# A change to a kernel

A Trainium2 kernel in raw Bass. Each change is traced through the code before it is run; then its result is given, and at the end why.

## The inputs

From the reference program:

~~~python
D_MODEL = 1024
BATCH = 1
SEQ = 512
DEPTH = 1
CONV_CH = D_MODEL
CONV_WIDTH = 31
HEAD_DIM = 64
N_Q_HEADS = 16
N_KV_HEADS = 2
GROUP = N_Q_HEADS // N_KV_HEADS
ATTN_W = N_Q_HEADS * HEAD_DIM
KV_W = N_KV_HEADS * HEAD_DIM
WINDOW = 128
BLOCK = 128
ROPE_THETA = 10000.0
PEER_HEADS = 8
N_KEYS = 128
N_EXPERTS = N_KEYS * N_KEYS
PEER_DKEY = 256
PEER_DHALF = PEER_DKEY // 2
PEER_TOPK = 16
PEER_CHUNK = 128
IN_COLS = 2 * CONV_CH + ATTN_W + 2 * KV_W + 2 * D_MODEL
EPS = 1e-6
NEG = -1e30
PLE_DIM = 256
D_FF = 2816
GLA_HEADS = 4
GLA_DK = 128
GLA_DV = 256
GLA_LOWRANK = 16
GLA_TAU = 16.0
GLA_CHUNK = 64
DSA_HEADS = 8
DSA_LATENT = 128
IDX_HEADS = 8
IDX_DIM = 64
TOPK_MAX = 256
Q_BLOCK = 128
REL_BUCKETS = 32
REL_MAX_DIST = 128
D_IN = sum(IN_SIZES)
_drawn_inputs = setup_inputs
def setup_inputs(seed=0):
    out = dict(first_inputs(seed))
    for name, value in second_inputs(seed + 1).items():
        if name != "x":
            out[name + "_2"] = value
    return out
def setup_inputs(seed=0):
    import zlib
    import numpy as np
    out = dict(_drawn_inputs(seed))
    spreads = {}
    factors = {'norm1_g': 4.358,
     'b_in': 5.183,
     'conv_b': 5.337,
     'conv_ln_g': 4.688,
     'conv_ln_b': 8.0,
     'attn_sinks': 8.0,
     'norm2_g': 5.932,
     'gla_alpha_b_2': 4.569,
     'gla_out_norm_2': 3.973,
     'ckv_norm_2': 6.699,
     'ffn2_norm_2': 3.331,
     'ple_norm_2': 6.674}
    for name, (base, spread) in spreads.items():
        noise = np.random.default_rng([zlib.crc32(name.encode()), seed]).standard_normal(out[name].shape)
        drawn = base * np.exp(spread * noise) if base else spread * noise
        out[name] = __import__('jax').numpy.asarray(drawn.astype(out[name].dtype))
    for name, factor in factors.items():
        out[name] = (out[name] * factor).astype(out[name].dtype)
    return out
~~~

## The kernel

This version passes the check below. Parts that the changes do not touch are left out, as marked.

~~~python
from contextlib import ExitStack
import numpy as np
import concourse.bass as bass
from concourse import mybir
F32 = mybir.dt.float32
BF16 = mybir.dt.bfloat16
F32R = mybir.dt.float32r
I32 = mybir.dt.int32
U32 = mybir.dt.uint32
ALU = mybir.AluOpType
ACT = mybir.ActivationFunctionType
AX = mybir.AxisListType
P = 128
S = 512
D = 1024
KT = D // P
NB = S // P
# ... lines 18 to 25 stand in the diff
SEL = 128
EPS = 1e-6
NEG = -1e30
TAKEN = -3e38
RING = 4
THREE = ((0, 0), (0, 1), (1, 0))
TWO_PI = 6.283185307179586
# ... lines 33 to 41 stand in the diff
    ("f2_in", 44), ("f2_out", 22), ("ple_proj", 2), ("ple_gate", 8),
]
START = {}
SLOTS = 0
for _name, _k in STREAM:
    START[_name] = SLOTS
    SLOTS += _k
WHOLE = {"gates", "misc", "ik", "iq", "dkv", "wide2", "gla_out", "ple_proj"}
# ... lines 50 to 66 left out
SQ = {"ident": 0, "mean": 128, "rot": 256, "iota": 384}
def tiles_of(slot):
    return slot.rearrange("p (k c) -> p k c", k=KT)
def view(ap, *dims):
    return bass.AP(tensor=ap.tensor, offset=ap.offset, ap=[ap.ap[0], *[list(d) for d in dims]])
def after(e, sem, n):
    if n > 0:
        e.wait_ge(sem, n)
def build(nc, a, out):
    ctx = ExitStack()
    def sb(c, name, shape, dt=F32):
        return c.enter_context(nc.sbuf_tensor(name, shape, dt))
    def sem(name):
        return ctx.enter_context(nc.semaphore("s_" + name))
    def sems(prefix, *names):
        return [sem(prefix + x) for x in names]
    def pair(c, shape, plain, rounded):
        with ExitStack() as here:
            x = sb(here, plain, shape, F32)
        return x, sb(c, rounded, shape, F32R)
    X = sb(ctx, "x_res", [P, KT, S])
    with ExitStack() as _a:
        H = sb(_a, "h_norm", [P, KT, S])
    with ExitStack() as _a:
        Hh = sb(_a, "h_norm_hi", [P, KT, S], F32R)
    Hl = sb(ctx, "h_low", [P, KT, S], F32R)
# ... lines 93 to 95 left out
    norm_sq = sb(ctx, "norm_sq", [P, 2, S])
    norm_r = sb(ctx, "norm_r", [P, S])
    root_warm = sb(ctx, "root_warm", [P, 1])
    PS = ctx.enter_context(nc.psum_tensor("ps", [P, 8, 512], F32))
    ident = sq[:, SQ["ident"]:SQ["ident"] + P]
    mean = sq[:, SQ["mean"]:SQ["mean"] + P]
    rot = sq[:, SQ["rot"]:SQ["rot"] + P]
    iota = sq[:, SQ["iota"]:SQ["iota"] + P]
    def c_(name, i=0):
        return cst[:, COL[name] + i:COL[name] + i + 1]
    arrive = [sem(f"slot{r}") for r in range(RING)]
    slot_done = sem("slot_done")
    s_hi, s_lo = sem("slot_hi"), sem("slot_lo")
    s_const, s_out = sem("const"), sem("out")
    CONST_IN = 48
    s_phase = sem("phase")
    n_sq, n_mm, n_root, n_inv, n_np, n_nh, n_h = sems(
# ... lines 113 to 119 left out
    def slot_hi(e, parts, n, buffers):
        after(e, slot_done, n - buffers + 1)
        e.wait_ge(arrive[n % RING], 16 * (n // RING + 1))
        e.activation(parts[:, n % buffers, 0, :], ring[:, n % RING, :], ACT.Copy).then_inc(s_hi, 1)
    def slot_lo(e, parts, n, buffers):
        e.wait_ge(s_hi, ORDINAL[n] + 1)
        e.tensor_tensor(parts[:, n % buffers, 1, :], ring[:, n % RING, :],
                        parts[:, n % buffers, 0, :].bitcast(F32), ALU.subtract).then_inc(s_lo, 1)
    def slot_parts(e, parts, n, buffers):
        e.wait_ge(s_lo, ORDINAL[n] + 1)
        return [parts[:, n % buffers, v, :] for v in range(2)]
    def slot_tiles(e, parts, n, buffers):
        return [tiles_of(x) for x in slot_parts(e, parts, n, buffers)]
    def product3(e, psum, w2, k, x2, start, stop):
        for v, (wv, xv) in enumerate(THREE):
            mm = e.matmul(psum, w2[wv][:, k, :], x2[xv], start=start and v == 0, stop=stop and v == 2)
        return mm
    def norm_root_act(e, i, ready=None):
        e.activation(root_warm[:, :], c_("one"), ACT.Sqrt)
        for k in range(KT):
            if ready:
                e.wait_ge(ready[0], ready[1] + k + 1)
            after(e, n_mm, KT * i + k - 1 if k >= 2 else KT * i)
# ... lines 143 to 154 stand in the diff
        e.reciprocal(norm_r[:, :], norm_r[:, :]).then_inc(n_inv, 1)
        e.wait_ge(n_inv, i + 1)
    def normed_row(e, row, k, gain):
        return e.scalar_tensor_tensor(out=row, in0=X[:, k, :], scalar=c_(gain, k), in1=norm_r[:, :],
                                      op0=ALU.mult, op1=ALU.mult)
    def norm_whole_dve(e, gain, dst):
        for k in range(KT):
            normed_row(e, dst[:, k, :], k, gain).then_inc(n_h, 1)
    def norm_parts_act(e, j, high, t):
        for k in range(KT):
            e.wait_ge(n_np, KT * j + k + 1)
            e.activation(high[:, k, :], t[:, k % t.shape[1], :], ACT.Copy).then_inc(n_nh, 1)
    def norm_parts_dve(e, j, gain, high, low, t, late=1):
        for k in range(KT + late):
            if k < KT:
                normed_row(e, t[:, k % t.shape[1], :], k, gain).then_inc(n_np, 1)
            if k >= late:
                m_ = k - late
                e.wait_ge(n_nh, KT * j + m_ + 1)
                e.tensor_tensor(low[:, m_, :], t[:, m_ % t.shape[1], :],
                                high[:, m_, :].bitcast(F32), ALU.subtract).then_inc(n_h, 1)
    def stream_sp(e):
        e.dma_start(cst[:, :], a["cols"]).then_inc(s_const, 16)
        e.dma_start(X[:, :, :], a["xT"].rearrange("(k p) s -> p k s", p=P)).then_inc(s_const, 16)
# ... lines 179 to 185 stand in the diff
    U = sb(m, "conv_in", [P, KT, TAPS - 1 + S])
    Y, Y_lo = pair(m, [P, KT, S], "conv_out", "conv_out_lo")
    Q, Q_lo = pair(m, [P, KT, S], "q_raw", "m1_merged_lo")
    with ExitStack() as last:
        O_lo = sb(last, "attn_lo", [P, KT, S], F32R)
    with ExitStack() as first:
        xh, xl = [sb(first, "m1_x_" + v, [P, KT, S], F32R) for v in ("hi", "lo")]
        w1 = sb(first, "m1_slots", [P, 2, 2, D], F32R)
# ... lines 194 to 203 left out
    Sb = sb(m, "scores", [P, 2, NB, 2 * P])
# ... lines 205 to 213 left out
    m1_in, m1_pos, m1_zero, m1_ang, m1_trig = sems("m1_", "in", "positions", "zero", "angles", "trig")
    g1_gate, g1_done, q_out = sems("m1_", "glu_gate", "glu_done", "q_out")
    k_out, k_rot, k_cos, k_done, v_done = sems("m1_", "k_out", "k_rot", "k_cos", "k_done", "v_done")
    (at_rot, at_cos, at_qr, at_sc, at_max, at_ex, at_tr, at_pt, at_pv, at_on, at_ot, at_oe,
     at_gate) = sems("at_", "rot", "qcos", "qr", "scores", "max", "exp", "trans", "probsT", "pv",
                     "norm", "oT", "o_out", "gate")
    m1_ao, m1_gated, m1_sg, m1_zh, m1_zl, m1_merged, m1_added = sems(
        "m1_", "attn_out", "attn_gated", "sigmoid", "rhs_hi", "rhs_lo", "merged", "added")
    ln_in, ln_mu, ln_xc, ln_sq, ln_mm, ln_root, ln_g, ln_silu = sems(
# ... lines 223 to 227 left out
    def mixer1_pe(e):
        e.wait_ge(s_const, CONST_IN)
        norm_root_pe(e, 0)
        for p in range(KT):
            for j in range(2):
                w2 = slot_tiles(e, w1, n_glu + 2 * p + j, 2)
                after(e, g1_done, p - 1)
                for k in range(KT):
                    if p == 0 and j == 0:
                        e.wait_ge(n_h, k + 1)
# ... lines 238 to 241 left out
        for t in range(KT):
            w2 = slot_tiles(e, w1, n_q + t, 2)
# ... lines 244 to 247 left out
        e.wait_ge(q_out, KT)
        for j in range(2):
            w2 = slot_tiles(e, w1, n_kv + j, 2)
# ... lines 251 to 253 left out
        w2 = slot_tiles(e, w1, n_kv + 2, 2)
# ... lines 255 to 303 left out
        for t in range(KT):
            w2 = slot_tiles(e, w1b, n_ao + t, 2)
# ... lines 306 to 321 left out
        for t in range(KT):
            w2 = slot_tiles(e, w1b, n_co + t, 2)
# ... lines 324 to 330 left out
        for t in range(KT):
            w2 = slot_tiles(e, w1b, n_wo + t, 2)
# ... lines 333 to 342 left out
    def mixer1_act(e):
# ... lines 344 to 369 left out
        def gate(t, j):
            e.wait_ge(slot_done, n_g + 2 * t + j + 1)
            e.activation(G[:, 2 * t + j, :], PS[:, 7, :], ACT.Identity, bias=c_("b_gates", 2 * t + j))\
                .then_inc(at_gate, 1)
# ... lines 374 to 408 left out
        e.activation(ra[:, :], PS[:, 6, :], ACT.Sqrt, bias=c_("eps")).then_inc(ln_root, 1)
        for c in range(KT):
            e.wait_ge(ln_g, c + 1)
            e.activation(Y[:, c, :], Y[:, c, :], ACT.Silu, bias=c_("ln_b", c)).then_inc(ln_silu, 1)
            e.wait_ge(ln_silu, c + 1)
            e.activation(z_hi[:, c, :], Y[:, c, :], ACT.Copy).then_inc(m1_zh, 1)
# ... lines 415 to 451 left out
    def mixer1_dve(e):
# ... lines 453 to 496 left out
        e.tensor_tensor(V[:, 1:, :], PS[:, 2, :].rearrange("p (n c) -> p n c", n=NB),
                        view(bv[:, :], [0, NB], [1, P]), ALU.add).then_inc(v_done, 1)
# ... lines 499 to 509 left out
        for g, t, b in HEAD_TILES:
# ... lines 511 to 515 left out
            e.tensor_tensor(qr[:, b, :], ra[:, :], rb[:, :], ALU.add).then_inc(at_qr, 1)
# ... lines 517 to 531 left out
            for h in range(2):
# ... lines 533 to 541 left out
                e.tensor_tensor(osb[:, :, h * HD:(h + 1) * HD],
                                PS[:, 3 if h else 6, 0:NB * HD].rearrange("p (n c) -> p n c", n=NB),
                                view(st[:, h, 5, :], [1, NB], [0, HD]), ALU.mult).then_inc(at_on, 1)
# ... lines 545 to 548 left out
        for c in range(KT):
            e.tensor_tensor(Y[:, c, :], Y[:, c, :], PS[:, 5, :], ALU.subtract).then_inc(ln_xc, 1)
# ... lines 551 to 556 left out
        for t in range(KT):
# ... lines 558 to 563 left out
            e.tensor_copy(q_hi[:, t, :], Q[:, t, :])
            e.drain()
            e.tensor_tensor(Q_lo[:, t, :], Q[:, t, :], q_hi[:, t, :].bitcast(F32), ALU.subtract)\
                .then_inc(m1_merged, 1)
        for t in range(KT):
            e.wait_ge(slot_done, n_wo + t + 1)
            e.scalar_tensor_tensor(out=X[:, t, :], in0=PS[:, t % 4, :], scalar=1.0, in1=X[:, t, :],
                                   op0=ALU.mult, op1=ALU.add).then_inc(m1_added, 1)
# ... lines 572 to 582 stand in the diff
        work = sb(sc, "scores_left", [P, 8, NKEY])
        cand = sb(sc, "sums", [P, NB, TOPK * TOPK])
        cand2 = sb(sc, "sums_left", [P, NB, TOPK * TOPK])
        with ExitStack() as only_norm:
            p_normed = sb(only_norm, "normed", [P, 4, S])
        eq_a, eq_b = [sb(sc, x_ + "_hot", [P, NB * TOPK, TOPK], BF16) for x_ in ("row", "col")]
        T = sb(sc, "picks", [P, 3, NB, PH * TOPK])
        top = sb(sc, "top", [P, 8, TOPK])
        idx = sb(sc, "top_index", [P, 8, TOPK], U32)
        idxf = sb(sc, "top_index_f", [P, 8, TOPK], BF16)
        best = sb(sc, "best", [P, NB, TOPK])
# ... lines 594 to 774 stand in the diff
            e.drain()
            for c in range(n):
                e.max_index(index[:, c, 0:8], vals[:, c, 0:8], values(c))
                ins = e.match_replace(left[:, c, :], vals[:, c, 0:8], values(c), TAKEN)
            if taken:
                ins.then_inc(taken, 1)
            e.drain()
# ... lines 782 to 787 left out
        for h in range(PH):
            ks = slice(h * TOPK, (h + 1) * TOPK)
            e.drain()
            e.wait_ge(p_sc, 2 * h + 2)
# ... lines 792 to 815 left out
        e.drain()
        e.tensor_tensor(g2, g2, view(gsum[:, :], [1, NB * PH], [0, TOPK]), ALU.subtract).then_inc(t_gx, 1)
        e.wait_ge(t_ge, 1)
        e.tensor_reduce(gsum[:, :], g2, AX.X, ALU.add)
        e.drain()
        e.reciprocal(gsum[:, :], gsum[:, :])
        e.drain()
# ... lines 823 to 887 stand in the diff
            self.i, self.j = (3, 2) if n == 1 else (5, 4)
            self.n0, self.nd = START[f"f{n}_in"], START[f"f{n}_out"]
            with ExitStack() as c:
                self.F = [sb(c, f"ffn{n}_hidden_{v}", [P, FT, S], F32R) for v in ("hi", "lo")]
# ... lines 892 to 905 stand in the diff
                    mm = product3(e, PS[:, 2 * (p % 2) + j, :], w2, k, (Hh[:, k, :], f.low[:, k, :]),
# ... lines 907 to 917 stand in the diff
            mm.then_inc(slot_done, 1)
        norm_root_pe(e, f.i + 1)
        stage_end(e, 1 + 2 * f.n)
    def ffn_act(e, f):
        for n in range(2):
            slot_hi(e, f.parts, f.n0 + n, RING)
        norm_parts_act(e, f.j, Hh, f.tmp)
# ... lines 925 to 936 stand in the diff
            slot_lo(e, f.parts, n, RING)
        stage_end(e, 1 + 2 * f.n)
    def ffn_dve(e, f):
        norm_parts_dve(e, f.j, f"ffn{f.n}_n", Hh, f.low, f.tmp)
# ... lines 941 to 947 stand in the diff
            e.drain()
            e.tensor_tensor(f.F[1][:, p, :], t, f.F[0][:, p, :].bitcast(F32), ALU.subtract)\
# ... lines 950 to 956 stand in the diff
                                   op0=ALU.mult, op1=ALU.add).then_inc(f.added, 1)
        norm_root_dve(e, f.i + 1)
        stage_end(e, 1 + 2 * f.n)
    m = ExitStack()
    qk = sb(m, "gla_qk", [P, 2 * GH, S])
    with ExitStack() as last:
        w3b = sb(last, "m2_last_slots", [P, 2, 2, D], F32R)
# ... lines 964 to 1001 left out
    LO = [0, P, 3 * P, 6 * P, 10 * P]
    bias = sb(m, "bias_by_distance", [P, DH, S])
    qs = sb(m, "dq_static", [P, S])
    BS = sb(m, "bias_and_selection", [P, 10 * P])
    L = sb(m, "dsa_logits", [P, 10 * P])
# ... lines 1007 to 1015 left out
    b_mm, b_row, b_in, b_dram = sems("bias_", "product", "rows", "in", "dram")
    m2_in, m2_hd, m2_qk, m2_v, m2_decay, m2_wide = sems("m2_", "in", "evac", "qk", "v", "decay", "wide")
    c_root, c_sq, c_mm, c_nd, c_turn, c_tok = sems(
        "ckv_", "root", "square", "mean", "normed", "turned", "tokens")
    i_al, i_alo, i_ax, i_dot, i_rel, i_acc = sems(
        "ix_", "alpha", "alpha_out", "log", "dots", "relu", "sum")
    (l_b, l_d, l_e, l_q, l_k, l_s, l_p, l_el, l_kd, l_kt, l_ko, l_kv, l_st, l_o, l_or, l_on, l_ot,
     l_oo) = sems("gla_", "b", "diff", "exp", "q", "k", "scores", "picked", "el", "kd", "kdT",
                  "kd_out", "kv", "state", "o", "root", "o_norm", "oT", "o_out")
    s_bias, s_turn = sems("bias_", "tiles", "turned")
    s_silu, s_og, s_sg, s_y, s_mg, s_ad = sems(
        "m2_", "silu", "o_gated", "sigmoid", "gla_out", "merged", "added")
    (d_qs, d_bs, d_lg, d_l, d_nm, d_ex, d_nrm, d_tr, d_pt, d_pv, d_o, d_hi, d_lo) = sems(
# ... lines 1029 to 1034 left out
    def mixer2_pe(e):
# ... lines 1036 to 1057 left out
        e.matmul(PS[:, 7, :], mean, norm_sq[:, 0, :], start=True, stop=True).then_inc(c_mm, 1)
# ... lines 1059 to 1064 left out
        e.wait_ge(n_h, KT * 4 + KT)
        for x, (n, h) in enumerate(COMBOS):
            if x % 3 == 0:
                t = x // 3
                w2 = slot_tiles(e, w3, n_qk + t, 2)
# ... lines 1070 to 1084 left out
        for c in range(2):
            for kp in range(4):
                n_ = n_gv + 4 * c + kp
                w2 = [x.rearrange("p (k c) -> p k c", k=2) for x in slot_parts(e, w3, n_, 2)]
# ... lines 1089 to 1171 left out
        for t in range(KT):
            w2 = slot_tiles(e, w3b, n_do + t, 2)
# ... lines 1174 to 1180 left out
        for t in range(KT):
            w2 = slot_tiles(e, w3b, n_mo + t, 2)
# ... lines 1183 to 1192 left out
    def mixer2_act(e):
# ... lines 1194 to 1210 left out
        for h in range(GH):
            e.wait_ge(i_al, h + 1)
            ins = e.activation(la[:, h, :], PS[:, h, :], ACT.Identity, bias=c_("alpha_b", h))
# ... lines 1214 to 1237 left out
        e.activation(ex, ex, ACT.Exp, scale=-1.0)
        e.drain()
        e.activation(ex, ex, ACT.Ln, bias=c_("one")).then_inc(i_ax, 1)
# ... lines 1241 to 1247 left out
        def gate(h, r):
            e.wait_ge(slot_done, n_wide + 8 * h + r + 1)
            e.activation(wide[:, 8 * h + r, :], PS[:, 6 + r % 2, :], ACT.Copy).then_inc(m2_wide, 1)
# ... lines 1251 to 1281 left out
        for h in range(DH):
            e.wait_ge(d_nm, h + 1)
            for n in range(NB):
                seg = L[:, LO[n]:LO[n + 1]]
                ins = e.activation(seg, seg, ACT.Exp, bias=dst_[:, 0, n:n + 1], accum_out=dst_[:, 1, n:n + 1])
# ... lines 1287 to 1300 left out
    def mixer2_pool(e):
# ... lines 1302 to 1315 left out
        for h in range(DH):
# ... lines 1317 to 1321 left out
            for n in range(NB):
                ins = e.tensor_tensor(BS[:, LO[n]:LO[n + 1]], bias[:, h, 384 - n * P:512],
# ... lines 1324 to 1331 left out
    def mixer2_dve(e):
# ... lines 1333 to 1353 left out
        for _ in range(SEL // 8):
# ... lines 1355 to 1374 left out
        for h in range(GH):
# ... lines 1376 to 1416 left out
            for n in range(1, NB - 1):
                e.drain()
                ins = e.scalar_tensor_tensor(
# ... lines 1420 to 1425 left out
            for n in range(NB):
                ins = e.tensor_scalar(ot[:, n, :], PS[:, 4 + n // 2, (n % 2) * GDV:(n % 2 + 1) * GDV],
# ... lines 1428 to 1437 left out
        for h in range(DH):
            e.tensor_copy(bias[:, h, :], view(staged[h][:, S - 1:S], [-1, S])).then_inc(s_turn, 1)
        e.drain()
        for h in range(DH):
# ... lines 1442 to 1444 left out
            for n in range(NB):
                ins = e.scalar_tensor_tensor(
                    out=L[:, LO[n]:LO[n + 1]], in0=PS[:, LB[n], OFF[n]:OFF[n] + (n + 1) * P],
                    scalar=P ** -0.5, in1=BS[:, LO[n]:LO[n + 1]], op0=ALU.mult, op1=ALU.add)
            ins.then_inc(d_l, 1)
            e.drain()
            for n in range(NB):
                ins = e.tensor_reduce(dst_[:, 0, n:n + 1], L[:, LO[n]:LO[n + 1]], AX.X, ALU.max, negate=True)
            ins.then_inc(d_nm, 1)
# ... lines 1454 to 1457 left out
            for n in range(NB):
                seg = L[:, LO[n]:LO[n + 1]]
                ins = e.tensor_scalar(seg, seg, dst_[:, 2, n:n + 1], None, ALU.mult)
            ins.then_inc(d_nrm, 1)
# ... lines 1462 to 1474 left out
        for t in range(KT):
            e.wait_ge(slot_done, n_mo + t + 1)
            e.scalar_tensor_tensor(out=X[:, t, :], in0=PS[:, t % 4, :], scalar=1.0, in1=X[:, t, :],
                                   op0=ALU.mult, op1=ALU.add).then_inc(s_ad, 1)
# ... lines 1479 to 1488 left out
    e_in, e_pp, e_gate, e_added = sems("ple_", "in", "proj", "gate", "out")
    npj, npg = START["ple_proj"], START["ple_gate"]
    def ple_pe(e):
# ... lines 1492 to 1502 left out
        for t in range(KT):
            w2 = slot_tiles(e, w4, npg + t, RING)
            after(e, e_gate, t - 3)
            for k in range(KT):
                if t == 0:
                    e.wait_ge(n_h, KT * 6 + k + 1)
# ... lines 1509 to 1511 left out
    def ple_act(e):
        e.dma_start(pT_[:, :, :], a["pT"].rearrange("(k p) s -> p k s", p=P)).then_inc(e_in, 16)
        for t in range(KT):
            e.wait_ge(slot_done, npj + t // 4 + 1)
            e.activation(pp[:, t, :], PS[:, t % 7, :], ACT.Copy).then_inc(e_pp, 1)
# ... lines 1517 to 1528 left out
    def ple_dve(e):
        norm_parts_dve(e, 5, "ple_n", Hh, l_lo, l_normed)
        e.drain()
        for t in range(KT):
# ... lines 1533 to 1536 left out
            e.tensor_tensor(X[:, t, :], X[:, t, :], gt[:, t, :], ALU.add).then_inc(e_added, 1)
        norm_root_dve(e, 7)
        norm_whole_dve(e, "final2", H)
    with nc.Block() as block:
        @block.sync
        def _(e):
            stream_sp(e)
            e.wait_ge(n_h, 8 * KT)
# ... lines 1545 to 1547 left out
        def _(e):
# ... lines 1549 to 1555 left out
        def _(e):
# ... lines 1557 to 1563 left out
        def _(e):
# ... lines 1565 to 1571 left out
        def _(e):
# ... lines 1573 to 1584 left out
def stream_parts(i):
    w_in = i["w_in"][0]
    val, gate, q, k, v, gates = (w_in[:, s:e] for s, e in (
        (0, 1024), (1024, 2048), (2048, 3072), (3072, 3200), (3200, 3328), (3328, 5376)))
    yield "glu", np.stack([tiles(gate), tiles(val)], 1).reshape(16, P, D)
    yield "q", tiles(q)
    yield "kv", tiles(np.concatenate([k[:, :64], k[:, :64], k[:, 64:], k[:, 64:], v], 1))
    yield "gates", tiles(gates)
    yield "attn_o", tiles(i["w_attn_o"][0])
    yield "conv_out", tiles(i["w_conv_out"][0])
# ... lines 1595 to 1606 stand in the diff
        yield f"f{n}_in", np.stack([tiles(w[:, :FT * P]), tiles(w[:, FT * P:])], 1).reshape(-1, P, D)
        yield f"f{n}_out", i[f"ffn{n}_w_out_2"][0].reshape(FT, P, D)
    w = i["mix_w_in_2"][0]
    at = np.cumsum([0, 512, 512, 1024, 1024, 16, 1024, 128, 512, 64, 8, 2048])
    gq, gk, gv, gr, ga, dq, dkv, iq, ik, iw, gates = (w[:, s:e] for s, e in zip(at[:-1], at[1:]))
    yield "misc", tiles(np.concatenate([ga, iw, np.zeros((D, P - 24), np.float32)], 1))
    yield "ik", tiles(np.concatenate([ik, ik], 1))
    yield "iq", tiles(iq)
# ... lines 1615 to 1623 left out
def level_masks():
    s_, t_ = np.arange(P)[:, None], np.arange(P)[None]
# ... lines 1626 to 1691 left out
~~~

## The check

Each version is built for the chip and then run in the instruction-level simulator with its race detector on. The run must end, and the outputs must be finite and agree with the reference within bounds. A version can fail by a data race, a semaphore race, a deadlock, NaN or inf, wrong values, a read of memory that it has not written, or a refusal by the build. The simulator fills memory that was never written with NaN and refuses most reads of bytes that still belong to an earlier tile. The race detector takes semaphore waits and drains, with what follows from them, as order. Queue order serves between TensorE's matmuls and transposes, except in the row-tile case below; on another engine it does not order a compute instruction's write after an earlier compute instruction's read, whatever the distance. It also counts as data races, when nothing orders them, two engines on one PSUM bank and 32-partition quadrant, reads included; two matmuls from different row tiles of one tiling mode into one bank and quadrant; and two Pool instructions in which different Q7 cores both read or both write the same 16 partitions, the cores being counted from each operand's start partition. A wait on an engine's compute instruction covers its earlier compute instructions. Most reads of SBUF or PSUM bytes last written under another tensor's name are refused, padding included.

## Change 1, to the kernel above

~~~diff
--- before.py
+++ after.py
@@ -18,8 +18,9 @@
 TAPS = 31
 HEADS, HD = 16, 64
 PH, NKEY, TOPK = 8, 128, 16
-NQ = 8
-JQ = NKEY // NQ
+UH = 4
+WT, WBLK = 4, 64
+HOTS, GBUF = 4, 3
 FT = 2816 // P
 GH, GDV = 4, 256
 DH = 8
@@ -33,9 +34,7 @@
 MAGIC = 12582912.0
 STREAM = [
     ("glu", 16), ("q", 8), ("kv", 3), ("gates", 16), ("attn_o", 8), ("conv_out", 8), ("w_out", 8),
-    ("peer_q_u0", 32), ("u1", 16),
-    *[(f"{kind}{q_ + 2 * (kind == 'u')}", 16) for q_ in range(6) for kind in "vu"],
-    ("v6", 16), ("v7", 16),
+    ("peer_heads", 48), ("peer_u", 96), ("peer_v", 128),
     ("f1_in", 44), ("f1_out", 22),
     ("misc", 1), ("ik", 1), ("iq", 4), ("dkv", 1), ("gqk", 8), ("gv", 8), ("wide2", 32),
     ("gla_out", 8), ("dsa_out", 8), ("mix_out", 8),
@@ -143,12 +142,12 @@
             e.activation(norm_sq[:, k % 2, :], X[:, k, :], ACT.Square).then_inc(n_sq, 1)
         e.wait_ge(n_mm, KT * i + KT)
         after(e, n_h, KT * i)
-        e.activation(norm_r[:, :], PS[:, 0 if i in (4, 6) else 7, :], ACT.Sqrt, bias=c_("eps"))\
+        e.activation(norm_r[:, :], PS[:, 0 if i in (2, 4, 6) else 7, :], ACT.Sqrt, bias=c_("eps"))\
             .then_inc(n_root, 1)
     def norm_root_pe(e, i):
         for k in range(KT):
             e.wait_ge(n_sq, KT * i + k + 1)
-            e.matmul(PS[:, 0 if i in (4, 6) else 7, :], mean, norm_sq[:, k % 2, :], start=k == 0,
+            e.matmul(PS[:, 0 if i in (2, 4, 6) else 7, :], mean, norm_sq[:, k % 2, :], start=k == 0,
                      stop=k == KT - 1).then_inc(n_mm, 1)
     def norm_root_dve(e, i):
         e.wait_ge(n_root, i + 1)
@@ -179,7 +178,11 @@
         e.dma_start(sq[:, :], a["squares"]).then_inc(s_const, 16)
         for n in range(SLOTS):
             after(e, slot_done, n - RING + 1)
+            if START["peer_v"] <= n < START["f1_in"]:
+                peer_sp_back(e, n - START["peer_v"])
             e.dma_start(ring[:, n % RING, :], a["stream"][n]).then_inc(arrive[n % RING], 16)
+            if 4 <= n - START["peer_heads"] < len(BEFORE_V) + 4:
+                peer_sp_out(e, n - START["peer_heads"] - 4)
     m = ExitStack()
     with ExitStack() as last:
         q_hi = sb(last, "m1_merged_hi", [P, KT, S], F32R)
@@ -572,11 +575,14 @@
         norm_root_dve(e, 1)
         stage_end(e, 1)
     m = ExitStack()
-    p_lo = sb(m, "peer_x_lo", [P, KT, S], F32R)
-    A, A_lo = pair(m, [P, 2 * JQ, S], "experts", "experts_lo")
+    w2p = sb(m, "peer_slots", [P, 2, 2, D], F32R)
     TT = sb(m, "picks_T", [P, 2, S])
-    gate_row = norm_r
-    w2p = sb(m, "peer_slots", [P, 2, 2, D], F32R)
+    gate_parts = sb(m, "gate_parts", [P, 3, S])
+    gate_bf = sb(m, "gate_bf16", [P, S], BF16)
+    iota_b = sb(m, "iota_bf16", [P, P], BF16)
+    hot_1 = sb(m, "key1_one_hot", [P, HOTS, WT, P], BF16)
+    hot_2 = sb(m, "gate_at_key2", [P, HOTS, WT, 3, P], BF16)
+    A = sb(m, "experts", [P, 2, 2, S])
     with ExitStack() as sc:
         keysT = sb(sc, "sub_keys_T", [P, 2 * PH, NKEY])
         qh = sb(sc, "peer_q", [P, 2, S])
@@ -594,181 +600,162 @@
         pos = sb(sc, "best_pos", [P, NB, TOPK], U32)
         pa, pb = sb(sc, "pos_row", [P, NB, TOPK], U32), sb(sc, "pos_col", [P, NB, TOPK], U32)
         gsum = sb(sc, "gate_sum", [P, NB * PH])
-    gp = sb(m, "gate_parts", [P, 3, S], BF16)
-    iota_b = sb(m, "iota_bf16", [P, P], BF16)
-    hot_i = sb(m, "key1_one_hot", [P, 2, 16, P], BF16)
-    hot_e = sb(m, "key2_one_hot", [P, 16, JQ], BF16)
-    hot_j = sb(m, "gate_at_key2", [P, 2, 16, 3, JQ], BF16)
-    two_w = sb(m, "gate_sum_of_parts", [P, 16, JQ])
-    G_hi = sb(m, "gated_hi", [P, JQ, S], F32R)
+    with ExitStack() as sc:
+        W_out = sb(sc, "gates_by_key", [P, 2, NKEY, WBLK])
+    with ExitStack() as sc:
+        W_in = sb(sc, "gates_back", [P, 2, S // WBLK, 4, WBLK])
+        A_in = sb(sc, "experts_back", [P, 2, 2, S])
+        GV = sb(sc, "gated", [P, 2, S])
+        G_hi, G_lo = [sb(sc, "gated_" + x_, [P, GBUF, S], F32R) for x_ in ("hi", "lo")]
     m.close()
     g2 = T[:, 2, :, :].rearrange("p n (h k) -> p (n h) k", k=TOPK)
-    GROUPS = S // 16
-    p_keys, p_q, p_sc, p_top, p_u = sems("peer_", "keys", "q_out", "scores", "top", "u_out")
+    gate_row = norm_r
+    W_dram = nc.dram_tensor("gates_dram", (NKEY // 4, P, S // WBLK, 4, WBLK), F32, kind="Internal").ap()
+    A_dram = nc.dram_tensor("experts_dram", (NKEY // 2, P, 2, S), F32, kind="Internal").ap()
+    p_keys, p_ev, p_sc, p_top = sems("peer_", "keys", "evacuated", "scores", "top")
     t_gx, t_ge, t_tab, t_tt, t_tabT = sems("gate_", "shifted", "exp", "table", "turned", "table_T")
-    x_hot, x_w, x_g, x_ve, x_gh, x_gl = sems(
-        "w_", "one_hot", "product", "gated", "v_out", "gated_hi", "gated_lo")
-    n_pq = START["peer_q_u0"]
-    def w_groups(kind, q0):
-        out_ = [[] for _ in range(16)]
-        if (kind, q0) == ("u", 1):
-            per, g0, quarter = 2, 0, 0
-        elif (kind, q0) == ("v", 6):
-            per, g0, quarter = 2, 0, 7
-        elif (kind, q0) == ("v", 7):
-            return out_
-        elif kind == "v":
-            per, g0, quarter = 1, 0, q0 + 1
-        else:
-            per, g0, quarter = 1, GROUPS // 2, q0 - 1
-        early = kind == "u" or q0 == 6
-        for s_ in range(16):
-            if early and s_ == 15:
-                continue
-            for t in range(2 * per if early and s_ == 14 else per):
-                out_[s_].append((quarter, g0 + per * s_ + t))
-        return out_
-    WINDOWS = [("u", 1)]
-    for _q in range(6):
-        WINDOWS += [("v", _q), ("u", _q + 2)]
-    WINDOWS += [("v", 6), ("v", 7)]
+    w_hot, w_mm, w_ev = sems("w_", "one_hot", "product", "evacuated")
+    w_out = [sem(f"w_out{i}") for i in range(2)]
+    w_in = [sem(f"w_in{i}") for i in range(2)]
+    a_out = [sem(f"experts_out{i}") for i in range(2)]
+    a_in = [sem(f"experts_in{i}") for i in range(2)]
+    v_g, v_hi, v_lo, v_out, v_add = sems("v_", "gated", "gated_hi", "gated_lo", "out", "added")
+    n_p, n_v = START["peer_heads"], START["peer_v"]
+    BEFORE_V = []
+    for _h in range(PH):
+        BEFORE_V += [("q", 2 * _h), ("q", 2 * _h + 1)] + [("u", UH * _h + _j) for _j in range(UH)]
+    BEFORE_V += [("u", _j) for _j in range(UH * PH, NKEY)]
+    TURN = UH * PH + 2
+    GROUPS = S // WT
+    PER = WBLK // WT
+    def groups_after(j):
+        first, last = TURN + 1, NKEY - 8
+        if not first <= j <= last:
+            return range(0)
+        n = last - first + 1
+        return range(GROUPS * (j - first) // n, GROUPS * (j - first + 1) // n)
     def peer_pe(e):
         e.wait_ge(p_keys, 16)
-        for h in range(PH):
-            for c in range(2):
-                w2 = slot_tiles(e, w2p, n_pq + 4 * h + c, 2)
-                after(e, p_q, 2 * h)
-                for k in range(KT):
-                    if h == 0 and c == 0:
-                        e.wait_ge(n_h, KT + k + 1)
-                    mm = product3(e, PS[:, c, :], w2, k, (Hh[:, k, :], p_lo[:, k, :]), k == 0, k == KT - 1)
-                mm.then_inc(slot_done, 1)
-            for c in range(2):
-                e.wait_ge(p_q, 2 * h + c + 1)
+        for i, (kind, j) in enumerate(BEFORE_V):
+            if kind == "u" and j == TURN:
+                e.wait_ge(t_tab, 1)
+                for v in range(3):
+                    for n in range(NB):
+                        mm = e.transpose(PS[:, 4 + v, n * P:(n + 1) * P], T[:, v, n, :], ident)
+                    mm.then_inc(t_tt, 1)
+            w2 = slot_tiles(e, w2p, n_p + i, 2)
+            after(e, p_ev, i - 1)
+            for k in range(KT):
+                if i == 0:
+                    e.wait_ge(n_h, KT + k + 1)
+                mm = product3(e, PS[:, i % 2, :], w2, k, (Hh[:, k, :], Hl[:, k, :]), k == 0, k == KT - 1)
+            mm.then_inc(slot_done, 1)
+            if kind == "u" and j < UH * PH and j % UH == 0:
+                h = j // UH
                 after(e, p_top, h)
-                for n in range(NB):
-                    mm = e.matmul(PS[:, 2 + c, n * P:(n + 1) * P], qh[:, c, n * P:(n + 1) * P],
-                                  keysT[:, 2 * h + c, :], start=True, stop=True)
-                mm.then_inc(p_sc, 1)
-                w2 = slot_tiles(e, w2p, n_pq + 4 * h + 2 + c, 2)
-                after(e, p_u, 2 * h)
-                for k in range(KT):
-                    mm = product3(e, PS[:, 4 + c, :], w2, k, (Hh[:, k, :], p_lo[:, k, :]), k == 0,
-                                  k == KT - 1)
-                mm.then_inc(slot_done, 1)
-        e.wait_ge(t_tab, 1)
-        e.wait_ge(p_q, 2 * PH)
-        for v in range(3):
-            for n in range(NB):
-                mm = e.transpose(PS[:, v, n * P:(n + 1) * P], T[:, v, n, :], ident)
-            mm.then_inc(t_tt, 1)
-        e.wait_ge(t_tabT, 3)
-        def u_slot(q0, s_):
-            w2 = slot_tiles(e, w2p, START[f"u{q0}"] + s_, 2)
-            after(e, p_u, JQ * q0 + s_ - 1)
-            for k in range(KT):
-                mm = product3(e, PS[:, 4 + s_ % 2, :], w2, k, (Hh[:, k, :], p_lo[:, k, :]), k == 0,
-                              k == KT - 1)
+                for c in range(2):
+                    e.wait_ge(p_ev, i - 1 + c)
+                    for n in range(NB):
+                        mm = e.matmul(PS[:, 2 + c, n * P:(n + 1) * P], qh[:, c, n * P:(n + 1) * P],
+                                      keysT[:, 2 * h + c, :], start=True, stop=True)
+                    mm.then_inc(p_sc, 1)
+            if kind == "u":
+                for g in groups_after(j):
+                    if g == 0:
+                        e.wait_ge(t_tabT, 3)
+                    after(e, w_ev, g - 3)
+                    e.wait_ge(w_hot, g + 1)
+                    for t in range(WT):
+                        for v in range(3):
+                            mm = e.matmul(PS[:, 4 + g % 4, t * P:(t + 1) * P], hot_1[:, g % HOTS, t, :],
+                                          hot_2[:, g % HOTS, t, v, :], start=v == 0, stop=v == 2)
+                    mm.then_inc(w_mm, 1)
+        for j in range(NKEY):
+            w2 = slot_parts(e, w2p, n_v + j, 2)
+            e.wait_ge(v_lo, j + 1)
+            g_ = (G_hi[:, j % GBUF, :], G_lo[:, j % GBUF, :])
+            for d in (2, 3, 4, 5, 6, 7, 0, 1) if j == 0 else range(KT):
+                if j == 0 and d == 4:
+                    e.wait_ge(w_ev, GROUPS)
+                if j == 0 and d == 0:
+                    e.wait_ge(p_ev, len(BEFORE_V))
+                for y, (wv, xv) in enumerate(THREE):
+                    mm = e.matmul(PS[:, d, :], w2[wv][:, d * P:(d + 1) * P], g_[xv],
+                                  start=j == 0 and y == 0, stop=j == NKEY - 1 and y == 2)
+                if j == NKEY - 1 and d < KT - 1:
+                    mm.then_inc(v_out, 1)
             mm.then_inc(slot_done, 1)
-        def v_slot(q0, s_):
-            dh, t = s_ // 8, s_ % 8
-            w2 = slot_parts(e, w2p, START[f"v{q0}"] + s_, 2)
-            if dh == 0:
-                e.wait_ge(x_gl, JQ * q0 + 2 * t + 2)
-            for j in range(2):
-                g_ = (G_hi[:, 2 * t + j, :], A_lo[:, q0 % 2 * JQ + 2 * t + j, :])
-                for d in range(4):
-                    if t == 0 and j == 0:
-                        after(e, x_ve, 8 * q0 + (d + 1 if dh else 0))
-                    at = j * (D // 2) + d * P
-                    for y, (wv, xv) in enumerate(THREE):
-                        mm = e.matmul(PS[:, d, :], w2[wv][:, at:at + P], g_[xv],
-                                      start=t == 0 and j == 0 and y == 0,
-                                      stop=t == 7 and j == 1 and y == 2)
-            mm.then_inc(slot_done, 1)
-        def w_group(quarter, g):
-            i = GROUPS * quarter + g
-            after(e, x_g, i - 1)
-            e.wait_ge(x_hot, i + 1)
-            for u in range(16):
-                c = 2 * u * JQ
-                e.matmul(PS[:, 6 + g % 2, c:c + 2 * JQ], hot_i[:, g % 2, u, :],
-                         hot_j[:, g % 2, u, 0:2, :].rearrange("p v j -> p (v j)"),
-                         start=True, stop=False)
-                mm = e.matmul(PS[:, 6 + g % 2, c + JQ:c + 2 * JQ], hot_i[:, g % 2, u, :],
-                              hot_j[:, g % 2, u, 2, :], start=False, stop=True)
-            mm.then_inc(x_w, 1)
-        for kind, q0 in WINDOWS:
-            beside = w_groups(kind, q0)
-            for s_ in range(16):
-                if kind == "u":
-                    u_slot(q0, s_)
-                else:
-                    v_slot(q0, s_)
-                for quarter, g in beside[s_]:
-                    w_group(quarter, g)
         norm_root_pe(e, 2)
         norm_root_pe(e, 3)
         stage_end(e, 2)
-    def gated_hi(e, q0, j):
-        e.wait_ge(x_g, GROUPS * (q0 + 1))
-        e.activation(G_hi[:, j, :], A[:, q0 % 2 * JQ + j, :], ACT.Copy).then_inc(x_gh, 1)
-    def gated_lo(e, q0, j):
-        e.wait_ge(x_gh, JQ * q0 + j + 1)
-        e.tensor_tensor(A_lo[:, q0 % 2 * JQ + j, :], A[:, q0 % 2 * JQ + j, :],
-                        G_hi[:, j, :].bitcast(F32), ALU.subtract).then_inc(x_gl, 1)
-    def gated_tiles(kind, q0, s_):
-        if kind == "v" and s_ < 7:
-            return [(q0, 2 * s_ + 2 + j) for j in range(2)]
-        if s_ == 15 and kind == "u":
-            return [(q0 - 1, j) for j in range(2)]
-        if s_ == 15 and q0 == 6:
-            return [(7, j) for j in range(2)]
-        return []
     def peer_act(e):
         e.dma_start(keysT[:, :, :], a["keysT"]).then_inc(p_keys, 16)
-        slot_hi(e, w2p, n_pq, 2)
+        slot_hi(e, w2p, n_p, 2)
         norm_parts_act(e, 1, Hh, p_normed)
-        for h in range(PH):
-            for c in range(2):
-                slot_hi(e, w2p, n_pq + 4 * h + c + 1, 2)
-                e.wait_ge(slot_done, n_pq + 4 * h + c + 1)
-                after(e, p_sc, 2 * h)
-                e.activation(qh[:, c, :], PS[:, c, :], ACT.Copy).then_inc(p_q, 1)
-            for c in range(2):
-                slot_hi(e, w2p, n_pq + 4 * h + 3 + c, 2)
-                e.wait_ge(slot_done, n_pq + 4 * h + 3 + c)
-                e.activation(A[:, 2 * h + c, :], PS[:, 4 + c, :], ACT.Gelu).then_inc(p_u, 1)
-        e.wait_ge(t_gx, 1)
-        e.activation(T[:, 2, :, :], T[:, 2, :, :], ACT.Exp).then_inc(t_ge, 1)
-        e.wait_ge(t_tt, 3)
-        for kind, q0 in WINDOWS:
-            n0 = START[f"{kind}{q0}"]
-            for s_ in range(16):
-                if n0 + s_ + 1 < START["f1_in"]:
-                    slot_hi(e, w2p, n0 + s_ + 1, 2)
-                for q_, j in gated_tiles(kind, q0, s_):
-                    gated_hi(e, q_, j)
-                if kind == "u":
-                    e.wait_ge(slot_done, n0 + s_ + 1)
-                    e.activation(A[:, q0 % 2 * JQ + s_, :], PS[:, 4 + s_ % 2, :], ACT.Gelu)\
-                        .then_inc(p_u, 1)
-        norm_root_act(e, 2, (x_ve, NQ * 8 - KT))
+        slot_hi(e, w2p, n_p + 1, 2)
+        for i, (kind, j) in enumerate(BEFORE_V):
+            e.wait_ge(slot_done, n_p + i + 1)
+            if kind == "q":
+                after(e, p_sc, j - 1)
+                e.activation(qh[:, j % 2, :], PS[:, i % 2, :], ACT.Copy).then_inc(p_ev, 1)
+            else:
+                if j % 2 == 0:
+                    after(e, a_out[j // 2 % 2], 16 * (j // 4))
+                e.activation(A[:, j // 2 % 2, j % 2, :], PS[:, i % 2, :], ACT.Gelu).then_inc(p_ev, 1)
+            slot_hi(e, w2p, n_p + i + 2, 2)
+            if kind == "u":
+                if j == TURN - 1:
+                    e.wait_ge(t_gx, 1)
+                    e.activation(T[:, 2, :, :], T[:, 2, :, :], ACT.Exp).then_inc(t_ge, 1)
+                for g in groups_after(j):
+                    b = g // PER
+                    if g % PER == 0:
+                        after(e, w_out[b % 2], 64 * (b // 2))
+                    e.wait_ge(w_mm, g + 1)
+                    e.activation(view(W_out[:, b % 2, 0, g % PER * WT:], [WBLK, NKEY], [1, WT]),
+                                 view(PS[:, 4 + g % 4, :], [1, NKEY], [P, WT]), ACT.Copy).then_inc(w_ev, 1)
+                    if g % PER == PER - 1:
+                        e.wait_ge(w_ev, g + 1)
+                        for c in range(4):
+                            e.dma_start(W_dram[8 * c:8 * c + 8, :, b, :, :].rearrange("g p i t -> p g (i t)"),
+                                        W_out[:, b % 2, 32 * c:32 * c + 32, :]
+                                        .rearrange("p (g i) t -> p g (i t)", i=4)).then_inc(w_out[b % 2], 16)
+        for j in range(NKEY + 2):
+            if j >= 2 and j < NKEY:
+                e.wait_ge(slot_done, n_v + j - 1)
+            if j < NKEY:
+                e.wait_ge(v_g, j + 1)
+                after(e, slot_done, n_v + j - GBUF + 1 if j >= GBUF else 0)
+                e.activation(G_hi[:, j % GBUF, :], GV[:, j % 2, :], ACT.Copy).then_inc(v_hi, 1)
+            if 2 <= j < NKEY:
+                slot_hi(e, w2p, n_v + j, 2)
+        norm_root_act(e, 2, (v_add, 0))
         norm_root_act(e, 3, (n_h, 2 * KT))
         stage_end(e, 2)
     def peer_pool(e):
-        for n in range(n_pq, n_pq + 33):
+        for n in range(n_p, n_v + NKEY):
             slot_lo(e, w2p, n, 2)
-        for kind, q0 in WINDOWS:
-            n0 = START[f"{kind}{q0}"]
-            for s_ in range(16):
-                if n0 + s_ + 1 < START["f1_in"]:
-                    slot_lo(e, w2p, n0 + s_ + 1, 2)
-                for q_, j in gated_tiles(kind, q0, s_):
-                    gated_lo(e, q_, j)
         stage_end(e, 2)
+    def peer_sp_back(e, j):
+        g = j // 4
+        if j == 0:
+            for x_ in range(2):
+                e.wait_ge(w_out[x_], 64 * (S // WBLK // 2))
+        if j % 4 == 0:
+            after(e, v_g, 4 * (g - 1))
+            e.dma_start(W_in[:, g % 2, :, :, :].rearrange("p b i t -> p (b i t)"),
+                        W_dram[g].rearrange("p b i t -> p (b i t)")).then_inc(w_in[g % 2], 16)
+        if j % 2 == 0:
+            e.wait_ge(a_out[j // 2 % 2], 16 * (j // 4 + 1))
+            after(e, v_g, j - 2)
+            e.dma_start(A_in[:, j // 2 % 2, :, :], A_dram[j // 2]).then_inc(a_in[j // 2 % 2], 16)
+    def peer_sp_out(e, i):
+        kind, j = BEFORE_V[i]
+        if kind == "u" and j % 2:
+            e.wait_ge(p_ev, i + 1)
+            e.dma_start(A_dram[j // 2], A[:, j // 2 % 2, :, :]).then_inc(a_out[j // 2 % 2], 16)
     def peer_dve(e):
-        norm_parts_dve(e, 1, "norm2", Hh, p_lo, p_normed)
+        norm_parts_dve(e, 1, "norm2", Hh, Hl, p_normed)
         def top16(values, left, vals, index, n, taken=None):
             for c in range(n):
                 e.max(vals[:, c, 0:8], values(c))
@@ -823,65 +810,52 @@
         e.tensor_tensor(g2, g2, view(gsum[:, :], [1, NB * PH], [0, TOPK]), ALU.mult).then_inc(t_tab, 1)
         for v in range(3):
             e.wait_ge(t_tt, v + 1)
-            e.tensor_copy(TT[:, v, :] if v < 2 else gate_row[:, :], PS[:, v, :]).then_inc(t_tabT, 1)
+            e.tensor_copy(TT[:, v, :] if v < 2 else gate_parts[:, 0, :], PS[:, 4 + v, :]).then_inc(t_tabT, 1)
         e.tensor_copy(iota_b[:, :], iota)
-        for v in range(3):
-            e.drain()
-            e.tensor_copy(gp[:, v, :], gate_row[:, :])
-            e.drain()
-            if v < 2:
-                e.tensor_tensor(gate_row[:, :], gate_row[:, :], gp[:, v, :], ALU.subtract)
-        def one_hots(quarter, g):
-            i, s0 = GROUPS * quarter + g, 16 * g
-            e.drain()
-            e.tensor_tensor(hot_e[:, :, :],
-                            TT[:, 1, s0:s0 + 16].unsqueeze(2).broadcast_to([P, 16, JQ]),
-                            iota_b[:, quarter * JQ:(quarter + 1) * JQ].unsqueeze(1)
-                            .broadcast_to([P, 16, JQ]), ALU.is_equal)
-            e.drain()
-            after(e, x_w, i - 1)
-            e.tensor_tensor(hot_i[:, g % 2, :, :],
-                            TT[:, 0, s0:s0 + 16].unsqueeze(2).broadcast_to([P, 16, P]),
-                            view(iota_b[:, :], [0, 16], [1, P]), ALU.is_equal)
-            e.tensor_tensor(hot_j[:, g % 2, :, :, :].rearrange("p s v j -> p v s j"),
-                            view(hot_e[:, 0, :], [0, 3], [1, 16 * JQ])
-                            .rearrange("p v (s j) -> p v s j", j=JQ),
-                            gp[:, :, s0:s0 + 16].unsqueeze(3).broadcast_to([P, 3, 16, JQ]),
-                            ALU.mult).then_inc(x_hot, 1)
-        def gate(quarter, g):
-            e.drain()
-            e.wait_ge(x_w, GROUPS * quarter + g + 1)
-            e.tensor_reduce(two_w[:, :, :],
-                            PS[:, 6 + g % 2, :].rearrange("p (s v j) -> p s j v", v=2, j=JQ),
-                            AX.X, ALU.add)
-            e.drain()
-            At = A[:, quarter % 2 * JQ:(quarter % 2 + 1) * JQ, g * 16:(g + 1) * 16]
-            e.tensor_tensor(At, two_w[:, :, :].rearrange("p s j -> p j s"), At, ALU.mult).then_inc(x_g, 1)
-        one_hots(0, 0)
-        for kind, q0 in WINDOWS:
-            n0, beside = START[f"{kind}{q0}"], w_groups(kind, q0)
-            if beside[0]:
-                e.wait_ge(p_u, JQ * (beside[0][0][0] + 1))
-            for s_ in range(16):
-                for x_, (quarter, g) in enumerate(beside[s_]):
-                    i = GROUPS * quarter + g + 1
-                    if i < NQ * GROUPS:
-                        one_hots(i // GROUPS, i % GROUPS)
-                    if x_ == 0 and kind == "v" and s_ in (7, 15):
-                        add_out(e, n0, s_ // 8)
-                    gate(quarter, g)
-                if kind == "v" and s_ in (7, 15) and not beside[s_]:
-                    add_out(e, n0, s_ // 8)
-            if kind == "v":
-                e.drain()
+        for v in range(2):
+            e.drain()
+            e.tensor_copy(gate_bf[:, :], gate_parts[:, v, :])
+            e.drain()
+            e.tensor_tensor(gate_parts[:, v + 1, :], gate_parts[:, v, :], gate_bf[:, :], ALU.subtract)
+        e.drain()
+        for g in range(GROUPS):
+            after(e, w_mm, g - HOTS + 1)
+            for t in range(WT):
+                s_ = WT * g + t
+                e.tensor_scalar(hot_1[:, g % HOTS, t, :], iota_b[:, :], TT[:, 0, s_:s_ + 1], None,
+                                ALU.is_equal)
+                for v in range(3):
+                    ins = e.tensor_scalar(hot_2[:, g % HOTS, t, v, :], iota_b[:, :], TT[:, 1, s_:s_ + 1],
+                                          gate_parts[:, v, s_:s_ + 1], ALU.is_equal, ALU.mult)
+            ins.then_inc(w_hot, 1)
+        for j in range(NKEY + 1):
+            if j < NKEY:
+                g = j // 4
+                if j % 4 == 0:
+                    e.wait_ge(w_in[g % 2], 16 * (g // 2 + 1))
+                if j % 2 == 0:
+                    e.wait_ge(a_in[j // 2 % 2], 16 * (j // 4 + 1))
+                e.tensor_tensor(GV[:, j % 2, :].rearrange("p (b t) -> p b t", t=WBLK),
+                                W_in[:, g % 2, :, j % 4, :],
+                                A_in[:, j // 2 % 2, j % 2, :].rearrange("p (b t) -> p b t", t=WBLK), ALU.mult)\
+                    .then_inc(v_g, 1)
+            if j:
+                i = j - 1
+                after(e, slot_done, n_v + i - GBUF + 1 if i >= GBUF else 0)
+                e.wait_ge(v_hi, i + 1)
+                e.tensor_tensor(G_lo[:, i % GBUF, :], GV[:, i % 2, :], G_hi[:, i % GBUF, :].bitcast(F32),
+                                ALU.subtract).then_inc(v_lo, 1)
+        for d in range(KT):
+            if d < KT - 1:
+                e.wait_ge(v_out, d + 1)
+            else:
+                e.wait_ge(slot_done, n_v + NKEY)
+            e.tensor_tensor(X[:, d, :], PS[:, d, :], X[:, d, :], ALU.add).then_inc(v_add, 1)
         norm_root_dve(e, 2)
         norm_whole_dve(e, "final1", X)
         norm_root_dve(e, 3)
         stage_end(e, 2)
-    def add_out(e, n0, dh):
-        e.wait_ge(slot_done, n0 + 8 * dh + 8)
-        for d in range(4):
-            e.tensor_tensor(X[:, dh * 4 + d, :], PS[:, d, :], X[:, dh * 4 + d, :], ALU.add).then_inc(x_ve, 1)
+    f_gate, f_hidden, f_down, f_added = sems("ffn_", "gate", "hidden", "down", "added")
     class Ffn:
         def __init__(self, n):
             self.n = n
@@ -892,14 +866,14 @@
                 self.low = sb(c, f"ffn{n}_x_lo", [P, KT, S], F32R)
                 self.tmp = sb(c, f"ffn{n}_tmp", [P, 4, S])
                 self.parts = sb(c, f"ffn{n}_slots", [P, RING, 2, D], F32R)
-            self.gate, self.hidden, self.down, self.added = sems(
-                f"ffn{n}_", "gate", "hidden", "down", "added")
+            self.gate, self.hidden, self.down, self.added = f_gate, f_hidden, f_down, f_added
+            self.p0, self.down0, self.added0 = FT * (n - 1), (KT - 1) * (n - 1), KT * (n - 1)
     ffns = [Ffn(1), Ffn(2)]
     def ffn_pe(e, f):
         for p in range(FT):
             for j in range(2):
                 w2 = slot_tiles(e, f.parts, f.n0 + 2 * p + j, RING)
-                after(e, f.hidden, p - 1)
+                after(e, f.hidden, f.p0 + p - 1)
                 for k in range(KT):
                     if p == 0 and j == 0:
                         e.wait_ge(n_h, KT * f.i + k + 1)
@@ -907,11 +881,11 @@
                                   k == 0, k == KT - 1)
                 mm.then_inc(slot_done, 1)
         for r in range(FT):
-            e.wait_ge(f.hidden, r + 1)
+            e.wait_ge(f.hidden, f.p0 + r + 1)
             w2 = slot_tiles(e, f.parts, f.nd + r, RING)
             for d in range(KT):
                 if r == 0 and d < 4:
-                    e.wait_ge(f.hidden, FT)
+                    e.wait_ge(f.hidden, f.p0 + FT)
                 mm = product3(e, PS[:, d, :], w2, d, (f.F[0][:, r, :], f.F[1][:, r, :]), r == 0, r == FT - 1)
                 if r == FT - 1 and d < KT - 1:
                     mm.then_inc(f.down, 1)
@@ -925,12 +899,12 @@
         for p in range(FT):
             slot_hi(e, f.parts, f.n0 + 2 * p + 2, RING)
             e.wait_ge(slot_done, f.n0 + 2 * p + 1)
-            after(e, f.hidden, p - 1)
+            after(e, f.hidden, f.p0 + p - 1)
             e.activation(f.tmp[:, p % 2, :], PS[:, 2 * (p % 2), :], ACT.Silu).then_inc(f.gate, 1)
             slot_hi(e, f.parts, f.n0 + 2 * p + 3, RING)
         for n in range(f.nd + 2, f.nd + FT):
             slot_hi(e, f.parts, n, RING)
-        norm_root_act(e, f.i + 1, (f.added, 0))
+        norm_root_act(e, f.i + 1, (f.added, f.added0))
         stage_end(e, 1 + 2 * f.n)
     def ffn_pool(e, f):
         for n in range(f.n0, f.nd + FT):
@@ -941,7 +915,7 @@
         for p in range(FT):
             t = f.tmp[:, p % 2, :]
             e.wait_ge(slot_done, f.n0 + 2 * p + 2)
-            e.wait_ge(f.gate, p + 1)
+            e.wait_ge(f.gate, f.p0 + p + 1)
             e.tensor_tensor(t, PS[:, 2 * (p % 2) + 1, :], t, ALU.mult)
             e.drain()
             e.tensor_copy(f.F[0][:, p, :], t)
@@ -950,7 +924,7 @@
                 .then_inc(f.hidden, 1)
         for d in range(KT):
             if d < KT - 1:
-                e.wait_ge(f.down, d + 1)
+                e.wait_ge(f.down, f.down0 + d + 1)
             else:
                 e.wait_ge(slot_done, f.nd + FT)
             e.scalar_tensor_tensor(out=X[:, d, :], in0=PS[:, d, :], scalar=0.5, in1=X[:, d, :],
@@ -1595,12 +1569,9 @@
     yield "w_out", tiles(i["w_out"][0])
     u = i["peer_u"][0].reshape(NKEY, NKEY, KT, P).transpose(1, 3, 2, 0).reshape(NKEY, P, D)
     pq = tiles(i["w_peer_q"][0]).reshape(PH, 2, P, D)
-    yield "peer_q_u0", np.concatenate([pq, u[:JQ].reshape(PH, 2, P, D)], 1).reshape(32, P, D)
-    v = i["peer_v"][0].reshape(NKEY, NQ, JQ // 2, 2, 2, D // 2).transpose(1, 4, 2, 0, 3, 5)
-    for q_ in range(NQ):
-        if q_:
-            yield f"u{q_}", u[q_ * JQ:(q_ + 1) * JQ]
-        yield f"v{q_}", v[q_].reshape(JQ, P, D)
+    yield "peer_heads", np.concatenate([pq, u[:UH * PH].reshape(PH, UH, P, D)], 1).reshape(-1, P, D)
+    yield "peer_u", u[UH * PH:]
+    yield "peer_v", i["peer_v"][0].reshape(NKEY, NKEY, D).transpose(1, 0, 2)
 def stream_parts2(i):
     for n in (1, 2):
         w = i[f"ffn{n}_w_in_2"][0]
~~~

### Trace

1. The diff, hunk by hunk.
- Constants: NQ and JQ go; UH=4, WT=4, WBLK=64, HOTS=4, GBUF=3 come.
- STREAM: PEER becomes 48+96+128 slots.
- Norm root: i=2 moves from bank 7 to bank 0.
- stream_sp: `peer_sp_back` before and `peer_sp_out` after the ring DMA.
- Buffers: `w2p`, `gate_parts`, `gate_bf`, `hot_1`, `hot_2`, `A`, then `W_out` and `W_in/A_in/GV/G_hi/G_lo` in scopes over the score scratch; two DRAM tensors.
- PEER code on all engines: banks 0-1 for q/u, 2-3 scores, 4-7 gates, 0-7 for V.
- DVE tail: one-hots, gating loop over two `GV` halves, `v_add`.
- Ffn: four semaphores shared by both FFNs with offsets p0, down0, added0.
- Host packing of the u and v slots.

2. Space. Fixed peer tensors: 16384+4096+6144+1024+256+4096+12288+8192 = 52480 bytes per partition. `W_out` is 2·128·64·4 = 65536; the last scope is 16384+8192+4096+12288 = 40960, inside it. The visible residents (X, H, Hl at 16 KiB each, a 16 KiB ring, norms) add roughly 75 KB. The total is clearly below 208 KiB, though `cst` is among lines left out.

3. Slots. BEFORE_V has 8·6+96 = 144 entries, equal to 48+96. Host order per head is q,q,u,u,u,u, as in BEFORE_V. u slot j puts key1 on output partitions; V slot j has key1 on rows. The gate product gives PS[key1, t, key2], stored as `W_out[key1, key2, t]`. Values are consistent.

4. Banks 0/1. Slot i writes bank i%2 after `after(e, p_ev, i - 1)`, so evacuation i-2 is done. For q, `after(e, p_sc, j - 1)`: j=2 needs p_sc 1, head 0's c=0 read of `qh[0]`; j=3 needs 2. Closed.

5. Turn at u 34. PE waits t_tab, transposes into banks 4-6, and DVE copies out. Group 0 (u 35) waits `t_tabT` 3. Group 4 in bank 4 waits w_ev 1. 128 groups over u 35..120 give one or two per u. ACT evacuates them in the same iterations. DVE refills `hot_1` under `after(e, w_mm, g - HOTS + 1)`: g=4 needs 1. No cycle. ACT supplies `t_ge` at u 33, ahead of PE's wait.

6. Gate parts: does bf16 lose accuracy? `gate_parts[1]` is gate minus its bf16 value, and `[2]` the remainder; each write is separated by drains, including `gate_bf` between its two uses. `hot_2` has two fp32 pointer scalars, sharing a dtype as the Trainium skill requires. Key indices up to 127 are exact in bf16. Closed.

7. `W_out` over score scratch: the first ACT write follows w_mm 1, which follows t_tabT 3, which covers earlier DVE work and the transposes of `T`. Its half is rewritten after `after(e, w_out[b % 2], 64 * (b // 2))`: b=2 needs 64, four DMAs of 16. The final SP wait is 64·4 = 256 on each, matching four blocks per parity. All four DMAs of a block must finish before the next block on that semaphore. `W_in` and `A_in` come after that wait on SP. Closed.

8. Experts through DRAM. Pair q of `A` goes out after p_ev; ACT rewrites half q%2 after a_out reaches 16·(q//2). One DMA per semaphore is in flight. On the way back, j=4 needs v_g 2, so tiles 0 and 1, the earlier readers of that `A_in` half, are done; `W_in` g=2 needs v_g 4. The last pair waits a_out[1] ≥ 16·32 = 512, which 32 pairs supply.

9. Could SP deadlock? At n_v it waits for w_out and a_out[0] ≥ 16, whose producers need only slots already issued (groups end at u 120). At n_v+4 it waits slot_done n_v+1, V slot 0, which needs tiles 0 and 1, both served by the DMAs issued at n_v. ACT's `slot_hi` for n_v and n_v+1 are issued in BEFORE_V iterations 142 and 143. No cycle.

10. Gating loop on `GV`, two halves. The writer at iteration j is `e.tensor_tensor(GV[:, j % 2, :]...` with v_g. The readers are ACT's `e.activation(G_hi[:, j % GBUF, :], GV[:, j % 2, :], ACT.Copy)` and, one iteration later on DVE, `e.tensor_tensor(G_lo[:, i % GBUF, :], GV[:, i % 2, :], ...)`. By hand:
- DVE j=0: write GV[0].
- DVE j=1: write GV[1]; wait v_hi 1; read GV[0].
- DVE j=2: wait a_in[1] ≥ 16; write GV[0].
- after waiting v_hi 2: read GV[1].
- DVE j=3: no wait (3%4 and 3%2 are nonzero); write GV[1].
ACT's read is ordered, since v_hi i+1 is taken before. Is DVE's own read ordered before the rewrite?

11. At j=3 the rewrite of GV[1] is the very next DVE instruction after the `G_lo` read of GV[1] (i=1). No drain and no wait stands between them, and the check states that queue order on this engine does not order a write after an earlier read. At j=2 the one wait is a_in[1]. SP issued that DMA after w_out, a_out[1], and a v_g count of 0, none of which follows `G_lo` of tile 0. So that one is open too.

12. Could a later even trip be covered? At j=64, `A_in` needs v_g 62 and slot_done n_v+61, covering tiles up to 61 (v_g) and V slot 60 (v_lo 61). The read in question is `G_lo` of tile 62. Not covered. The last trips, 126 and 127, are the same. For contrast, `norm_parts_dve` uses four buffers in this stage: before rewriting row k it has waited n_nh for m=k-2, ACT there waited n_np k-1, and that increment follows the subtract of row k-4. With two buffers and the same one-step delay, that chain falls short in the new loop.

13. `G_hi`/`G_lo` on three buffers: both engines wait slot_done for tile j-3 (`n_v + j - GBUF + 1`), and PE took v_lo before reading. Closed.

14. V banks at j=0. Order 2,3,4..7,0,1: d=4 waits w_ev 128, d=0 waits p_ev 144; banks 2/3 were read by DVE before t_tabT. At the end, bank 0 is rewritten by norm 2 only after n_sq, which follows v_add 1. Bank 7 for norm 3 follows all of `v_add`. Closed.

15. Shared FFN semaphores: FFN 2 offsets are 22, 7 and 8, matching 22 gate/hidden increments, 7 down (d<KT-1), 8 added. Closed.

16. Verdict forecast: the build should go through and the values are right in program order, but `GV` is rewritten by DVE after its own unordered read, on every schedule from tile 2 on. A data race is the first expected failure. No other fault was found.

Verdict before the run: it fails with a data race (chance of passing: 6 in 100).

### Result

The version read memory that it had not written, or went out of bounds.

~~~text
RuntimeError: Attempt to read data for sbuf tensor h_norm_hi (id: 8) accessed memory that's potentially conflicting with
  - h_low (line 77, 
~~~

## Trying a fix

The message, cut after its first conflict, refuses a read of `h_norm_hi`; tensor id 8 is `Hh`, and `line 77` belongs to `h_low`, its conflict. The scopes holding `H` and `Hh` close before `Hl` is taken, so all three start at the same address and each has 16384 bytes. The change drops `p_lo` and gives `Hl` to `norm_parts_dve` and `product3`. The subtract of row m reads `high[:, m, :]` and writes `low[:, m, :]` over those very bytes, so the next reader of `Hh`, PE among them, finds them under the other name. Both parts must live until the last u slot, so the low one needs bytes of its own: `p_lo` in `m`, before the scopes, beside `W_out`. Steps 10 to 12 show a second, separate fault, the unordered rewrite of `GV`; a drain before that write orders it.

~~~diff
--- before.py
+++ after.py
@@ -576,4 +576,5 @@
         stage_end(e, 1)
     m = ExitStack()
+    p_lo = sb(m, "peer_x_lo", [P, KT, S], F32R)
     w2p = sb(m, "peer_slots", [P, 2, 2, D], F32R)
     TT = sb(m, "picks_T", [P, 2, S])
@@ -649,5 +650,5 @@
                 if i == 0:
                     e.wait_ge(n_h, KT + k + 1)
-                mm = product3(e, PS[:, i % 2, :], w2, k, (Hh[:, k, :], Hl[:, k, :]), k == 0, k == KT - 1)
+                mm = product3(e, PS[:, i % 2, :], w2, k, (Hh[:, k, :], p_lo[:, k, :]), k == 0, k == KT - 1)
             mm.then_inc(slot_done, 1)
             if kind == "u" and j < UH * PH and j % UH == 0:
@@ -756,5 +757,5 @@
             e.dma_start(A_dram[j // 2], A[:, j // 2 % 2, :, :]).then_inc(a_out[j // 2 % 2], 16)
     def peer_dve(e):
-        norm_parts_dve(e, 1, "norm2", Hh, Hl, p_normed)
+        norm_parts_dve(e, 1, "norm2", Hh, p_lo, p_normed)
         def top16(values, left, vals, index, n, taken=None):
             for c in range(n):
@@ -836,4 +837,5 @@
                 if j % 2 == 0:
                     e.wait_ge(a_in[j // 2 % 2], 16 * (j // 4 + 1))
+                e.drain()
                 e.tensor_tensor(GV[:, j % 2, :].rearrange("p (b t) -> p b t", t=WBLK),
                                 W_in[:, g % 2, :, j % 4, :],
~~~

`p_lo` shares no bytes with `Hh`, so both parts stay readable. The peer tensors become 52480 + 16384 = 68864 bytes; with `W_out` that is 134400, and with X, the one shared H region, the ring and the norms roughly 192000, under about 212,800 unless the left-out constants are large. The drain follows the `G_lo` read of the same `GV` half and brings no wait on another engine, hence no cycle. The remaining risk is a fault in the new DRAM path or left-out lines. Chance of passing: 83 in 100.

The patched version passed the check.

The run confirms that both rounded parts stay readable and that 16384 more bytes fit; it does not confirm the `GV` race, since the drain was never tested apart from `p_lo` (nor was the patched version run on a chip). The patch cures the fault. It gives up the reuse of `Hl`, and from trip 2 on the product now waits for the previous `G_lo` subtract. On trips 0 and 1 no `G_lo` subtract has come before, so the drain is not needed there.

## Why change 1 failed

The deciding rule is the check's: most reads of bytes last written under another tensor's name are refused. Before the change `p_lo`, allocated in `m`, kept the low part off the bytes of `Hh`.

The second fault falls under another of its rules: on DVE, queue order does not order a write after an earlier read. The drain supplies that order.

A chip would be harmed by the first fault too (not run): the rounded activations are gone, and the small remainders stand in both operands.

The trace in hindsight. No step followed `Hl`. Step 1 did not record that `p_lo` was removed. Step 2 counted "X, H, Hl at 16 KiB each" as separate residents, which is false for `H` and `Hl`: they lie on the same 16 KiB, so its sum for the residents is 16 KiB too high, though the total still fits. `Hh` lies there too, and the step left it out. The two `with ExitStack() as _a:` blocks directly above `Hl` show this, as does the `pair` helper, which uses the same pattern. Reading which tensor `low` became in `norm_parts_dve` would then have shown the high part overwritten.

Steps 10 to 12 named a second fault, the rewrite of `GV` after DVE's own read. Its counts stand under the check's ordering rule, but the failing run did not report it, and the patched version puts a drain before that write. Step 16 ranked this race first and added that no other fault was found, which missed the one reported. Its clause "the values are right in program order" is false: in program order too, the remainders replace the high parts before PE reads them.

To carry over. When a change replaces a buffer by an existing one, find the scope in which each tensor used beside it was allocated: a tensor made after a closed `ExitStack` may lie on the bytes of the one still being read.
